# A change to a kernel

A Trainium2 kernel in Tile. Each change is traced through the code before it is run; then its result is given, and at the end why.

## The inputs

From the reference program:

~~~python
D_MODEL = 2048
BATCH = 1
SEQ = 512
DEPTH = 1
ATTN_WIDTH = D_MODEL // 2
ATTN_HEAD_DIM = 128
ATTN_HEADS = ATTN_WIDTH // ATTN_HEAD_DIM
DILATED_BRANCHES = ((128, 1), (512, 4), (2048, 16))
ROPE_THETA = 500000.0
ROPE_DIM = ATTN_HEAD_DIM // 4
HG_WIDTH = D_MODEL - ATTN_WIDTH
HG_EXPAND = 128
HG_HEADS = HG_WIDTH // HG_EXPAND
HG_CHUNK = 64
MIX_WIDTH = ATTN_WIDTH + HG_WIDTH
IN_COLS = 3 * ATTN_WIDTH + 4 * HG_WIDTH
D_FF = 4 * D_MODEL
N_MOD = 6
EPS = 1e-6
kernel_name = 'hybrid_dilated_attn_hgrn2_block'
_drawn_inputs = setup_inputs
def setup_inputs(seed: int = 0) -> dict:
    key = jax.random.key(seed)
    ks = jax.random.split(key, 20)
    f32 = jnp.float32
    nrm = lambda k, shape, scale: jax.random.normal(k, shape, f32) * scale
    gain = lambda k, shape: 1.0 + 0.05 * jax.random.normal(k, shape, f32)
    x = jax.random.normal(ks[0], (BATCH, SEQ, D_MODEL), f32)
    c = jax.random.normal(ks[1], (BATCH, D_MODEL), f32)
    positions = (jnp.arange(SEQ, dtype=jnp.int32)[None, :]
                 + jax.random.randint(ks[2], (BATCH, 1), 0, 4096, dtype=jnp.int32))
    return {
        'x': x,
        'c': c,
        'positions': positions,
        'norm1_w': gain(ks[3], (DEPTH, D_MODEL)),
        'w_ada': nrm(ks[4], (DEPTH, D_MODEL, N_MOD * D_MODEL), 0.5 * D_MODEL ** -0.5),
        'b_ada': nrm(ks[5], (DEPTH, N_MOD * D_MODEL), 0.02),
        'w_in': nrm(ks[6], (DEPTH, D_MODEL, IN_COLS), D_MODEL ** -0.5),
        'q_norm_w': gain(ks[7], (DEPTH, ATTN_HEAD_DIM)),
        'k_norm_w': gain(ks[8], (DEPTH, ATTN_HEAD_DIM)),
        'attn_out_norm_w': gain(ks[9], (DEPTH, ATTN_WIDTH)),
        'hg_lb_logits': nrm(ks[10], (DEPTH + 1, HG_WIDTH), 0.5),
        'hg_norm_w': gain(ks[11], (DEPTH, HG_EXPAND)),
        'w_out': nrm(ks[12], (DEPTH, MIX_WIDTH, D_MODEL), MIX_WIDTH ** -0.5),
        'norm2_w': gain(ks[13], (DEPTH, D_MODEL)),
        'w_ff1': nrm(ks[14], (DEPTH, D_MODEL, D_FF), D_MODEL ** -0.5),
        'w_ff2': nrm(ks[15], (DEPTH, D_FF, D_MODEL), D_FF ** -0.5),
    }
def setup_inputs(seed=0):
    import zlib
    import numpy as np
    out = dict(_drawn_inputs(seed))
    spreads = {}
    factors = {'norm1_w': 4.863,
     'q_norm_w': 8.0,
     'k_norm_w': 8.0,
     'attn_out_norm_w': 31.162,
     'hg_lb_logits': 7.483,
     'hg_norm_w': 7.366,
     'norm2_w': 8.0}
    for name, (base, spread) in spreads.items():
        noise = np.random.default_rng([zlib.crc32(name.encode()), seed]).standard_normal(out[name].shape)
        drawn = base * np.exp(spread * noise) if base else spread * noise
        out[name] = __import__('jax').numpy.asarray(drawn.astype(out[name].dtype))
    for name, factor in factors.items():
        out[name] = (out[name] * factor).astype(out[name].dtype)
    return out
~~~

## The kernel

This version passes the check below. Parts that the changes do not touch are left out, as marked.

~~~python
from contextlib import ExitStack
import concourse.bass as bass
import concourse.tile as tile
from concourse import mybir
from concourse._compat import with_exitstack
from concourse.masks import make_identity
F32 = mybir.dt.float32
F32R = mybir.dt.float32r
I32 = mybir.dt.int32
AF = mybir.ActivationFunctionType
ALU = mybir.AluOpType
AX = mybir.AxisListType
P = 128
D = 2048
S = 512
NK = D // P
NT = S // P
AH = 8
HH = 8
DH = 128
FF = 4 * D
EPS = 1e-6
MAGIC = 12582912.0
# ... lines 24 to 27 left out
NLEV = 6
QS = float(DH) ** -0.5
def _split(nc, pool, src, n=512, eng=None, scale=None):
    hi = pool.tile([P, 512], F32R, name="whi", tag="whi")[:, 0:n]
    lo = pool.tile([P, 512], F32R, name="wlo", tag="wlo")[:, 0:n]
    if scale is None:
        nc.scalar.copy(hi, src)
        _split.low = (eng or nc.vector).tensor_tensor(lo, src, hi.bitcast(F32), op=ALU.subtract)
    else:
        nc.scalar.activation(hi, src, AF.Copy, scale=scale)
        _split.low = nc.vector.scalar_tensor_tensor(lo, src, scale, hi.bitcast(F32), op0=ALU.mult, op1=ALU.subtract)
    return hi, lo
@with_exitstack
def hybrid_block(ctx, tc, x, c, positions, norm1_w, w_ada, b_ada, w_in, q_norm_w, k_norm_w,
# ... lines 42 to 48 left out
    win_v = w_in[0].rearrange("(k p) n -> p k n", p=P)
# ... lines 50 to 52 left out
    const = ctx.enter_context(tc.tile_pool(name="const", bufs=1))
    pw = ctx.enter_context(ExitStack())
    wr = pw.enter_context(tc.tile_pool(name="wr", bufs=4))
    pa = ctx.enter_context(ExitStack())
    ca = pa.enter_context(tc.tile_pool(name="ca", bufs=1))
    dr = ctx.enter_context(tc.tile_pool(name="dr", bufs=1, space=bass.MemoryType.DRAM))
    ps = ctx.enter_context(tc.tile_pool(name="ps", bufs=4, space=bass.MemoryType.PSUM))
    def bank(name, tag="bg"):
        return ps.tile([P, 512], F32, name=name, tag=tag)
    ident = const.tile([P, P], F32, name="ident")
    make_identity(nc, ident)
    mhalf = const.tile([P, 32], F32, name="mhalf")
    pool.memset(mhalf, -0.5)
    sc = const.tile([P, NK], F32, name="sc")
    dve.memset(sc, 0.0)
    act.activation(sc, sc, AF.Sigmoid)
    crow = ca.tile([P, P], F32, name="crow", tag="rows")
# ... lines 70 to 74 left out
    n1c = const.tile([P, NK], F32, name="n1c")
    dve.tensor_copy(n1c, ps_c[:, NK:2 * NK])
    bcol = const.tile([P, 96], F32, name="bcol")
# ... lines 78 to 80 left out
    rows = ca.tile([P, P], F32, name="rows", tag="rows")
    pool.memset(rows, 0.0)
    posi = ca.tile([NT, P], I32, name="posi")
# ... lines 84 to 88 left out
    cols = const.tile([P, 48], F32, name="cols")
    n2c, aoc, hgc, posc = cols[:, 0:16], cols[:, 16:24], cols[:, 40:41], cols[:, 44:48]
    rw = ca.tile([P, 2, 32], F32, name="rw")
    wcol = ca.tile([P, 2], F32, name="wcol")
# ... lines 93 to 96 left out
    lnc_sb = ca.tile([P, 512], F32, name="lnc_sb")
    pool.dma_start(lnc_sb, lnc)
    hgm = ca.tile([P, NLEV, 32], F32, name="hgm")
    pool.dma_start(hgm, hgmask.rearrange("p (l t) -> p l t", t=32))
    ifq = ca.tile([P, 16], F32, name="ifq")
    pool.dma_start(ifq, inv_freq.broadcast_to([P, 16]))
    asked, marks = [None], []
    def gemv(view, vec, col0, n=512, early=False):
        accs = [(work("acc") if early else gv.tile([P, 512], F32, name="acc"))[:, 0:n] for _ in range(2)]
        nk = 512 // n
        for k0 in range(0, NK, nk):
            raw = slot("araw") if early else gv.tile([P, 512], F32, name="araw", bufs=4)
# ... lines 109 to 120 left out
    def run_all(g):
        for _ in g:
            pass
        return gemv.acc
    def to_cols(accs, dst):
        nb = accs[0].shape[1] // P
        parts = 1 if nb == 4 else 2
        if parts == 1:
            dve.tensor_tensor(accs[0], accs[0], accs[1], op=ALU.add)
        yield
        pc = bank("pc")
        for j in range(nb):
            for u in range(parts):
                c = (j * parts + u) * P
                pe.transpose(pc[:, c:c + P], accs[u][:, j * P:(j + 1) * P], ident)
        for j in range(nb):
            c = pc[:, j * parts * P:(j + 1) * parts * P]
            act.activation(c, c, AF.Copy, accum_out=dst[:, j:j + 1])
    g1c = const.tile([P, NK], F32, name="g1c")
    s1c = const.tile([P, NK], F32, name="s1c")
    g2c = const.tile([P, NK], F32, name="g2c")
    s2c = const.tile([P, NK], F32, name="s2c")
    gcol = const.tile([P, NK], F32, name="gcol")
    def mod_cols(kind, b, dst, nw, n=512, early=False):
        for _ in gemv(ada_v, sc, kind * D + b * n, n, early):
            yield
        nb = n // P
        d = dst[:, b * nb:(b + 1) * nb]
        yield from to_cols(gemv.acc, d)
        dve.tensor_tensor(d, d, bcol[:, kind * NK + b * nb:kind * NK + (b + 1) * nb], op=ALU.add)
        if nw is not None:
            mod_cols.last = dve.scalar_tensor_tensor(d, d, 1.0, nw[:, b * nb:(b + 1) * nb], op0=ALU.add, op1=ALU.mult)
        yield
    def mod_rows(kind, dst, lag=3):
        col = gcol
        for b in range(4):
            yield from mod_cols(kind, b, col, None)
        for _ in range(lag):
            yield
        pr = bank("pr")
        pe.transpose(pr[0:NK, 0:P], col, ident)
        row = work("row")
        act.copy(row[0:NK, 0:P], pr[0:NK, 0:P])
        nc.sync.dma_start(dst.rearrange("o (r p) -> (o r) p", p=P), row[0:NK, 0:P])
        yield
    evacuated = []
    def load_w(view, k0, c0, n=512, eng=None, ahead=True, raws=None, behind=False, cast_behind=False, gain=None):
        with tc.high_priority() if ahead else ExitStack():
            raw = wr.tile([P, 2, n], F32, name="wraw", tag="raw", bufs=4)
            with tc.issue_after(marks[-3].ins) if behind else ExitStack():
                nc.sync.dma_start(raw, view[:, k0:k0 + 2, c0:c0 + n])
            if raws is not None:
                raws[:] = [raw[:, 0], raw[:, 1]]
            with tc.issue_after(evacuated[0].ins) if cast_behind and evacuated else ExitStack():
                return [_split(nc, wr, raw[:, j], n, eng if j else None, None if gain is None else gain[:, k0 + j:k0 + j + 1])
                        for j in range(2)]
    def tok_mm(banks, hi, lo, whi, wlo, first, last):
        for ti in range(NT):
            ts = slice(ti * P, (ti + 1) * P)
            pe.matmul(banks[ti], lhsT=hi[:, ts], rhs=whi, start=first, stop=False)
            pe.matmul(banks[ti], lhsT=hi[:, ts], rhs=wlo, start=False, stop=False)
            pe.matmul(banks[ti], lhsT=lo[:, ts], rhs=whi, start=False, stop=last)
    def ch_mm(banks, hi, lo, whi, wlo, first, last):
        for j in range(len(banks)):
            js = slice(j * P, (j + 1) * P)
            pe.matmul(banks[j], lhsT=whi[:, js], rhs=hi, start=first, stop=False)
            pe.matmul(banks[j], lhsT=whi[:, js], rhs=lo, start=False, stop=False)
            pe.matmul(banks[j], lhsT=wlo[:, js], rhs=hi, start=False, stop=last)
    def rstd_of(dst, ss, n, inv_n):
        dve.tensor_scalar(dst, ss, inv_n, EPS, op0=ALU.mult, op1=ALU.add)
        pool.tensor_tensor(dst, dst, mhalf[:, 0:n], op=ALU.pow)
    io = pa.enter_context(tc.tile_pool(name="io", bufs=30))
    pk = ctx.enter_context(ExitStack())
    gv = pk.enter_context(tc.tile_pool(name="gv", bufs=2))
    wk = pk.enter_context(tc.tile_pool(name="wk", bufs=8))
    atp = pk.enter_context(tc.tile_pool(name="atp", bufs=1))
    sm = pk.enter_context(tc.tile_pool(name="sm", bufs=4))
    edge = ctx.enter_context(tc.tile_pool(name="edge", bufs=1, side="right"))
    edge.tile([P, 24], F32, name="edge_pad")
    ph1 = ctx.enter_context(ExitStack())
    ph0 = ctx.enter_context(ExitStack())
    hp1 = ph1.enter_context(tc.tile_pool(name="hp1", bufs=1, side="right"))
    hp0 = ph0.enter_context(tc.tile_pool(name="hp0", bufs=1, side="right"))
    def slot(name, dt=F32):
        return io.tile([P, 512], dt, name=name, tag="io")
    def work(name, dt=F32):
        return wk.tile([P, 512], dt, name=name, tag="wk")
    def pair(i):
        return [(hp0, hp1)[i % 2].tile([P, S], F32R, name=f"{c}{i}", tag=f"{c}{i}") for c in ("hi", "lo")]
    def split_to(hl, src):
        act.copy(hl[0], src)
        dve.tensor_tensor(hl[1], src, hl[0].bitcast(F32), op=ALU.subtract)
# ... lines 213 to 215 left out
    def first_groups(c_f, c_q, before, after):
        bt = [bank("prj", tag="mm") for _ in range(4)]
        bc = [bank("prc") for _ in range(2)]
        for k0 in range(0, NK, 2):
            before(k0)
            wt = load_w(win_v, k0, c_f, ahead=False, gain=g1c)
            wc = load_w(win_v, k0, c_q, 256, None, ahead=False, gain=g1c)
            for j in range(2):
                k = k0 + j
                ch_mm(bt, hhi[k], hlo[k], *wt[j], k == 0, k == NK - 1)
                ch_mm(bc, hhi[k], hlo[k], *wc[j], k == 0, k == NK - 1)
            after(k0)
        return bt, bc
    shift_done, behind = set(), []
    def shift_gen(b):
        yield from mod_cols(0, b, s1c, None, 512, True)
        shift_done.add(b)
    def shift_block(k0):
        behind.extend((k0, k0 + 1))
        for _ in range(8):
            bg_step()
        while k0 == NK - 2 and len(shift_done) < 4:
            bg_step()
        for k in [k for k in behind if k // 4 in shift_done]:
            shifted(k)
            behind.remove(k)
    def shifted(k):
        for d in (hhi[k], xnT[k]):
            act.activation(d, xnT[k], AF.Identity, scale=g1c[:, k:k + 1], bias=s1c[:, k:k + 1])
        dve.tensor_tensor(hlo[k], xnT[k], hhi[k].bitcast(F32), op=ALU.subtract)
    bgw = []
    def bg_step():
        while bgw:
            try:
                return next(bgw[0])
            except StopIteration:
                bgw.pop(0)
    tasks = []
    def tick(n=1):
        for _ in range(n):
            while tasks:
                try:
                    next(tasks[0])
                    break
                except StopIteration:
                    tasks.pop(0)
    owed = [0.0]
    def project(c0, mm, rate=1.85, after=None):
        banks = [bank("prj", tag="mm") for _ in range(4)]
        for k0 in range(0, NK, 2):
# ... lines 266 to 280 left out
    def split_mix():
        if len(mixp) == NK or mix[korder[len(mixp)]] is None:
            return False
        mixp.append(pair(len(mixp)))
        split_to(mixp[-1], mix[korder[len(mixp) - 1]])
        return True
    def split_early(k):
        if k >= 8 and len(mixp) < k - 1:
            split_mix()
    def evac(banks, name):
        ts = []
        for ti in range(NT):
            t = slot(name)
            with tc.high_priority():
                evacuated[:] = [act.copy(t, banks[ti])]
            ts.append(t)
        return ts
    def qk_norm(ts, i, rs):
        for ti in range(NT):
            jk = wk.tile([P, 512], F32, name="jk", tag="ev", bufs=2)
# ... lines 301 to 305 left out
            r = sm.tile([P, 4, 4, 16], F32, name="rot", bufs=2)
# ... lines 307 to 322 left out
    def qk(c0, name, i):
        ts = evac(project(c0, tok_mm), name)
        rs = sm.tile([P, NT, 4], F32, name=f"rs{i}", bufs=2)
        bgw.insert(0, qk_norm(ts, i, rs))
        return ts if i else (ts, rs)
    def attention(qr, ks, vs):
        qs, rsq = qr
        place = {3: (0, 0), 2: (1, 0), 0: (1, 384), 1: (2, 0)}
        def heads_t(h):
            tT = []
            for i, src in enumerate((qs, ks)):
                pt = bank("ptq")
                for ti in range(NT):
                    pe.transpose(pt[:, ti * P:(ti + 1) * P], src[ti][:, h * DH:(h + 1) * DH], ident)
                t = work("qT")
                act.activation(t, pt, AF.Copy, scale=wcol[:, i:i + 1])
                tT.append(t)
            return tT
        def scores(h, qT, kT):
            lsum = sm.tile([P, NT], F32, name="lsum")
            m = sm.tile([P, NT], F32, name="m")
# ... lines 344 to 373 left out
        def values(h, p_sb, lsum):
            hs = slice(h * DH, (h + 1) * DH)
            po = bank("po")
            for ti in range(NT):
                b, o = place[ti]
                for sj in range(ti + 1):
                    pe.matmul(po[:, ti * P:(ti + 1) * P], lhsT=p_sb[b][:, o + sj * P:o + (sj + 1) * P],
                              rhs=vs[sj][:, hs], start=sj == 0, stop=sj == ti)
            dve.reciprocal(lsum, lsum)
            for ti in range(NT):
                dve.tensor_scalar(qs[ti][:, hs], po[:, ti * P:(ti + 1) * P], lsum[:, ti:ti + 1], None, op0=ALU.mult)
# ... lines 385 to 400 left out
    def attention_norm(aos):
        ssa = sm.tile([P, NT, 2], F32, name="ssa", bufs=1)
        ra = sm.tile([P, NT], F32, name="ra", bufs=1)
        for ti in range(NT):
            for u in range(2):
                jk = wk.tile([P, 512], F32, name="jk", tag="ev", bufs=2)
                act.activation(jk, aos[u][ti], AF.Square, accum_out=ssa[:, ti, u:u + 1])
        dve.tensor_reduce(ra, ssa, axis=AX.X, op=ALU.add)
# ... lines 409 to 413 left out
    def attention_out(aos):
        for u in range(2):
            for h in range(4):
                to_mix(u * 4 + h, aos[u], slice(h * DH, (h + 1) * DH), aoc[:, u * 4 + h:u * 4 + h + 1])
                yield
    def to_mix(k, src, hs, wcol):
        pt = bank("ptm")
        for ti in range(NT):
            pe.transpose(pt[:, ti * P:(ti + 1) * P], src[ti][:, hs], ident)
        mix[k] = slot("mix")
        act.activation(mix[k], pt, AF.Identity, scale=wcol)
    at_bufs = []
    def forget(hd, src, f, bias=0.0):
        act.activation(f, src, AF.Sigmoid, bias=bias)
        dve.tensor_scalar(f, f, omlb[:, hd:hd + 1], lb[:, hd:hd + 1], op0=ALU.mult, op1=ALU.add)
    def hgrn_q(ht):
# ... lines 430 to 436 left out
        for q in qs:
            sg = wk.tile([P, 512], F32, name="sg", tag="ev", bufs=2)
# ... lines 439 to 442 left out
    def blocks32(dst, lhs, rhs):
        for b in range(16):
            r0 = (b % 4) * 32
            bs = slice(b * 32, b * 32 + 32)
            pe.matmul(dst[r0:r0 + 32, (b // 4) * 32:(b // 4) * 32 + 32], lhsT=lhs[:, bs], rhs=rhs[:, bs],
                      start=True, stop=True)
    def hgrn_head(h, f, q, vs, ss, lead):
        hs = slice(h * DH, (h + 1) * DH)
        AT = at_bufs[h % 2]
        far_sb = atp.tile([P, 6, P], F32, name="far_sb")
# ... lines 453 to 455 left out
        near = sm.tile([P, 4, 32], F32, name="near", bufs=2)
        def level(L):
            with tc.high_priority(offset=400):
                return level_ops(L)
# ... lines 460 to 476 left out
        def masked(src, l0, nl):
            mt = work("mt")[:, 0:nl * P].rearrange("p (l b t) -> p l b t", l=nl, t=32)
            for l in range(nl):
                dve.tensor_tensor(mt[:, l], src[:, l], hgm[:, l0 + l:l0 + l + 1].broadcast_to([P, 4, 32]), op=ALU.mult)
            if nl == 4:
                dve.tensor_tensor(mt[:, 0:2], mt[:, 0:2], mt[:, 2:4], op=ALU.add)
            return mt
# ... lines 484 to 536 left out
        for u in range(2):
            pe.matmul(pE[:, u * 256:(u + 1) * 256], lhsT=z256[:, u * P:(u + 1) * P], rhs=z256[:, 256:512], start=True, stop=True)
        act.copy(far_sb[:, 2:6].rearrange("p b t -> p (b t)"), pE)
        yield
        if h == 2:
            yield
        tile_of = {(i, i): AT[:, i] for i in range(4)}
        for i, at in enumerate(((0, 1), (2, 3), (0, 2), (0, 3), (1, 2), (1, 3))):
            tile_of[at] = far_sb[:, i]
        po = bank("pho")
        for ti in range(NT):
            for sj in range(ti + 1):
                pe.matmul(po[:, ti * P:(ti + 1) * P], lhsT=tile_of[(sj, ti)], rhs=vs[sj][:, hs],
                          start=sj == 0, stop=sj == ti)
        act.copy(f, po)
        for ti in range(NT):
            t = slice(ti * P, (ti + 1) * P)
            act.activation(q[:, t], f[:, t], AF.Square, accum_out=ss[:, h, ti:ti + 1])
        yield
    def hgrn(fs, qs, vs, rs, lead=0):
        ss = sm.tile([P, 4, NT], F32, name="hss", bufs=2)
        for h in range(4):
            yield from hgrn_head(h, fs[h], qs[h], vs, ss, 0 if h else lead)
        rstd_of(rs.rearrange("p t h -> p (t h)"), ss.rearrange("p t h -> p (t h)"), 16, 1.0 / DH)
    def hg_gate(ht):
        gb = project(6144 + ht * 512, tok_mm, after=split_early if ht else None)
        gs = []
        for ti in range(NT):
            g = slot("gg")
            with tc.high_priority():
                evacuated[:] = [act.copy(g, gb[ti])]
            gs.append(g)
        for g in gs:
            sg = wk.tile([P, 512], F32, name="sg", tag="ev", bufs=2)
            act.activation(sg, g, AF.Tanh, scale=0.5)
            dve.tensor_scalar(sg, sg, 0.5, 0.5, op0=ALU.mult, op1=ALU.add)
            dve.tensor_tensor(g, g, sg, op=ALU.mult)
        return gs
    def hg_out(ht, gs, os_, rs):
        def normed(h):
            hs = slice(h * DH, (h + 1) * DH)
            for ti in range(NT):
                dve.scalar_tensor_tensor(gs[ti][:, hs], os_[h][:, ti * P:(ti + 1) * P], rs[:, h, ti:ti + 1],
                                         gs[ti][:, hs], op0=ALU.mult, op1=ALU.mult)
        def turned(h):
            to_mix(8 + ht * 4 + h, gs, slice(h * DH, (h + 1) * DH), hgc)
# ... lines 583 to 602 left out
    gate1 = dr.tile([1, D], F32, name="gate1")
    gate2 = dr.tile([1, D], F32, name="gate2")
# ... lines 605 to 608 left out
    for i in range(2):
        at = ca.tile([P, 4, P], F32, name=f"AT{i}")
        pool.memset(at, 0.0)
        at_bufs.append(at)
    def keep(banks, name, scale=1.0):
        ts = []
        for b in banks:
            t = slot(name)
            act.activation(t, b, AF.Copy, scale=scale)
            ts.append(t)
        return ts
    def shift_through(col0):
        yield from gemv(win_v, s1c, col0, early=col0 < 4096 + 512)
        col = sm.tile([P, 8], F32, name="scol", bufs=2)
        yield from to_cols(gemv.acc, col[:, 0:4])
        for h in range(4):
            if col0 == 3072:
                dve.tensor_scalar(col[:, 4 + h:5 + h], col[:, h:h + 1], QS, None, op0=ALU.mult)
                sg = wk.tile([P, 512], F32, name="sg", tag="ev", bufs=2)
                act.activation(sg, hq0[h], AF.Sigmoid, scale=1.0 / QS, bias=col[:, h:h + 1])
                dve.scalar_tensor_tensor(hq0[h], hq0[h], col[:, 4 + h:5 + h], sg, op0=ALU.add, op1=ALU.mult)
            else:
                f, hd = ((f0, h), (f1, 4 + h))[(col0 - 4096) // 512]
                forget(hd, f[h], f[h], col[:, h:h + 1])
        yield
    def first_stage(c_f, c_q):
        order = mybir.EngineType
        with tc.manual_schedule(engines={order.PE, order.SP, order.Activation, order.DVE}):
            return first_steps(c_f, c_q)
    def first_steps(c_f, c_q):
        scz = slot("scz").rearrange("p (k m) -> p k m", m=32)
        rbc = work("rbc")
        pool.memset(scz, 0.0)
        xs = [[slot("xs") for _ in range(4)] for _ in range(NT)]
        ssx = sm.tile([P, NT, 4], F32, name="ssx", bufs=1)
        rx = sm.tile([P, NT], F32, name="rx", bufs=1)
        xT, raws, wraws, accs, parts = [], {}, {}, {}, {}
        on_pe = (0, 1, 3, 5)
        def fetch_block(b):
            raws[b] = []
            for p in range(8):
                raw = gv.tile([P, 512], F32, name="araw", bufs=4) if p % 4 == 3 else slot("araw")
                raw = raw.rearrange("p (k n) -> p k n", n=256)
                asked[0] = nc.sync.dma_start(raw, ada_v[:, 2 * p:2 * p + 2, D + b * 256:D + (b + 1) * 256])
                raws[b].append(raw)
        def fetch_pair(k0):
            wraws[k0] = []
            for c, n in ((c_f, 512), (c_q, 256)):
                raw = wr.tile([P, 2, n], F32, name="wraw", tag="raw", bufs=4)
                asked[0] = nc.sync.dma_start(raw, win_v[:, k0:k0 + 2, c:c + n])
                wraws[k0].append(raw)
        def split_w(k):
            parts[k] = [_split(nc, wr, raw[:, k % 2], raw.shape[2], None, g1c[:, k:k + 1]) for raw in wraws[k - k % 2]]
        def split_x(ks):
            for k in ks:
                hl = pair(k)
                hhi.append(hl[0])
                hlo.append(hl[1])
                split_to(hl, xT[k])
        def squares(q):
            for ti in range(NT):
                jk = work("jk")
                with tc.issue_after(sc_ready.ins), tc.issue_after(sig_ready.ins):
                    if ti == NT - 1:
                        dve.tensor_tensor_reduce(jk, xs[ti][q], xs[ti][q], op0=ALU.mult, op1=ALU.add, scale=1.0, scalar=0.0,
                                                 accum_out=ssx[:, ti, q:q + 1])
                    else:
                        act.activation(jk, xs[ti][q], AF.Square, accum_out=ssx[:, ti, q:q + 1])
        def turn_x(q):
            for j in range(4):
                pt = bank("ptx", tag="mm")
                for ti in range(NT):
                    pe.transpose(pt[:, ti * P:(ti + 1) * P], xs[ti][q][:, j * P:(j + 1) * P], ident)
                t = slot("xT")
                dve.tensor_copy(t, pt)
                xT.append(t)
        def summed(b, rounds):
            if b not in accs:
                accs[b] = bank("gp")
            for r in rounds:
                for j in range(4):
                    k = 4 * r + j
                    pe.matmul(accs[b][32 * j:32 * j + 32, 0:256], lhsT=scz[:, k], rhs=raws[b][k // 2][:, k % 2],
                              start=r == 0, stop=r == 3)
        def summed_out(b):
            t = work("acc")[:, 0:256]
            act.copy(t, accs[b][:, 0:256])
            pc = bank("pc")
            for j in range(2):
                pe.transpose(pc[:, j * P:(j + 1) * P], t[:, j * P:(j + 1) * P], ident)
            dve.tensor_reduce(g1c[:, 2 * b:2 * b + 2], pc[:, 0:256].rearrange("p (j a m) -> p j a m", j=2, m=32)[:, :, :, 0],
                              axis=AX.X, op=ALU.add)
            finish_scale(b)
        def finish_scale(b):
            d = g1c[:, 2 * b:2 * b + 2]
            dve.tensor_tensor(d, d, bcol[:, NK + 2 * b:NK + 2 * b + 2], op=ALU.add)
            mod_cols.last = dve.scalar_tensor_tensor(d, d, 1.0, n1c[:, 2 * b:2 * b + 2], op0=ALU.add, op1=ALU.mult)
        def gathered(b):
            accs[b] = [work("acc")[:, 0:256] for _ in range(2)]
            for k in range(NK):
                raw, acc = raws[b][k // 2][:, k % 2], accs[b][k % 2]
                if k < 2:
                    dve.tensor_scalar(acc, raw, sc[:, k:k + 1], None, op0=ALU.mult)
                else:
                    dve.scalar_tensor_tensor(acc, raw, sc[:, k:k + 1], acc, op0=ALU.mult, op1=ALU.add)
        def gathered_out(b):
            for _ in to_cols(accs[b], g1c[:, 2 * b:2 * b + 2]):
                pass
            finish_scale(b)
        def token_scale():
            pr = bank("prow")
            for ti in range(NT):
                pe.transpose(pr[:, ti * P:(ti + 1) * P], rx[:, ti:ti + 1].broadcast_to([P, P]), ident)
            act.copy(rbc, pr)
        def scale_x(ks):
            for k in ks:
                dve.tensor_tensor(xT[k], xT[k], rbc, op=ALU.mult)
        for q in range(4):
            for ti in range(NT):
                asked[0] = nc.sync.dma_start(xs[ti][q], x_t[:, ti, q * 512:(q + 1) * 512])
        for q in range(4):
            squares(q)
            turn_x(q)
            if q == 0:
                dve.tensor_copy(scz[:, :, 0], sc)
                fetch_block(0)
                fetch_pair(0)
            if q:
                split_x((2 * q - 2, 2 * q - 1))
        fetch_block(1)
        fetch_pair(2)
        summed(0, range(4))
        summed_out(0)
        split_w(0)
        dve.tensor_reduce(rx, ssx, axis=AX.X, op=ALU.add)
        rstd_of(rx, rx, NT, 1.0 / D)
        split_w(1)
        fetch_block(2)
        bt = [bank("prj", tag="mm") for _ in range(4)]
        bc = [bank("prc") for _ in range(2)]
        def dense(k, between=None):
            fine, coarse = parts.pop(k)
            first, last = k == 0, k == NK - 1
            for n, (hs, w) in enumerate(((hhi, 0), (hlo, 0), (hhi, 1))):
                for banks, ws in ((bt, fine), (bc, coarse)):
                    for j in range(len(banks)):
                        pe.matmul(banks[j], lhsT=ws[w][:, j * P:(j + 1) * P], rhs=hs[k], start=first and n == 0,
                                  stop=last and n == 2)
                if n == 1 and between:
                    between()
        def next_scale(b):
            if b in on_pe:
                summed_out(b)
            elif b < 8:
                gathered_out(b)
        for k0 in range(0, NK, 2):
            b = k0 // 2 + 1
            if k0 + 4 < NK:
                fetch_pair(k0 + 4)
            if b + 2 < 8:
                fetch_block(b + 2)
            if 2 * b + 4 < NK:
                split_x((2 * b + 4, 2 * b + 5))
            if b < 8 and b not in on_pe:
                gathered(b)
            dense(k0)
            if b in on_pe:
                summed(b, range(4))
            if k0 == 0:
                token_scale()
            elif k0 < NK - 2 and b in on_pe:
                scale_x(range(k0, k0 + 4))
            elif k0 == NK - 2:
                scale_x((0, 1, 2, 3))
            dense(k0 + 1, lambda: next_scale(b))
            for k in (k0 + 2, k0 + 3):
                if k < NK:
                    split_w(k)
        scale_x(range(12, NK))
        xnT[:] = xT
        for _ in range(16):
            bg_step()
        return bt, bc, rbc
    def staggered(a, b, n_a, n_b):
        for g, n in ((a, n_a), (b, n_b)):
            for _ in range(n):
                next(g)
                yield
        yield from a
        yield from b
    bgw.append(staggered(shift_through(4096), shift_through(3072), NK + 1, 6))
    xnT = []
    bt, bc, rbc = first_stage(4096, 3072)
    f0 = keep(bt, "f")
    hq0 = keep(bc, "gq", QS)
    for t in f0 + hq0:
        pool.tensor_tensor(t, t, rbc, op=ALU.mult)
    with tc.issue_after(mod_cols.last.ins):
        posf = ca.tile([NT, P], F32, name="posf")
        dve.tensor_copy(posf, posi)
        ps_v = bank("ps_v")
        pe.transpose(ps_v[:, 0:P], rows, ident)
        pe.transpose(ps_v[:, P:P + NT], posf, ident[0:NT, 0:NT])
        dve.tensor_copy(cols[:, 0:41], ps_v[:, 0:41])
        dve.tensor_copy(posc, ps_v[:, P:P + NT])
        lbm = ca.tile([P, 8], F32, name="lbm")
        lbe = ca.tile([P, 16], F32, name="lbe")
        lb = ca.tile([P, 8], F32, name="lb")
        omlb = ca.tile([P, 8], F32, name="omlb")
# ... lines 818 to 826 left out
        rot_w = ca.tile([P, 2, 4, NT, 16], F32, name="rot_w")
        cosT, sinT = (work(n)[:, 0:NT * 16].rearrange("p (t f) -> p t f", f=16) for n in ("cosT", "sinT"))
        rp = work("rp")
        ang, rem, half, co = (rp[:, i * 64:(i + 1) * 64] for i in range(4))
        for ti in range(NT):
# ... lines 832 to 855 left out
        for i in range(2):
            for j, (tab, h) in enumerate(((cosT, 0), (sinT, 1), (cosT, 1), (sinT, 0))):
                w = rw[:, i:i + 1, h * 16:(h + 1) * 16].broadcast_to([P, NT, 16])
                pool.tensor_tensor(rot_w[:, i, j], tab, w, op=ALU.mult)
    bt, bc = first_groups(4096 + 512, 3072 + 256, lambda k0: None, shift_block)
    f1 = keep(bt, "f")
    hq0 += keep(bc, "gq", QS)
    for t in f1 + hq0[2:]:
        pool.tensor_tensor(t, t, rbc, op=ALU.mult)
    later.insert(0, shift_through(4096 + 512))
    ordered = ctx.enter_context(ExitStack())
    ordered.enter_context(tc.manual_schedule(engines={mybir.EngineType.PE}))
    hrs = [sm.tile([P, 4, NT], F32, name=f"hrs{i}", bufs=1) for i in range(2)]
# ... lines 869 to 871 left out
    bgw[:] = later
    tasks.append(hgrn(f0, hq0, hv0, hrs[0], 3))
    q0 = qk(0, "aq", 0)
    k0_ = qk(1024, "ak", 1)
# ... lines 876 to 878 left out
    hv1 = evac(project(5120 + 512, tok_mm), "gi")
    tasks.append(hgrn(f1, hq1, hv1, hrs[1]))
    q1 = qk(512, "aq", 0)
    k1 = qk(1024 + 512, "ak", 1)
# ... lines 883 to 885 left out
    tasks.append(attention_norm((q0[0], q1[0])))
    tasks.append(hg_out(0, gs, f0, hrs[0]))
    tasks.append(attention_out((q0[0], q1[0])))
    gs = hg_gate(1)
    tasks.append(hg_out(1, gs, f1, hrs[1]))
    while bgw:
        bg_step()
    def project_out(q, rate, after):
        banks = [bank("prj", tag="bg" if q % 2 and i < 2 else "mm") for i in range(4)]
        for i0 in range(0, NK, 2):
            for j, (whi, wlo) in enumerate(load_w(wout_v, korder[i0], q * 512, cast_behind=q == 0 and i0 == 2)):
                i = i0 + j
                while q == 0 and len(mixp) <= i:
                    if not split_mix():
                        tick()
                while q == 0 and split_mix():
                    pass
                tok_mm(banks, *mixp[i], whi, wlo, i == 0, i == NK - 1)
                tick(2 if q == 0 and i < 10 else 1)
                owed[0] += rate
                while owed[0] >= 1.0:
# ... lines 907 to 910 left out
    def nothing(i):
        pass
# ... lines 913 to 917 left out
    up = pw.enter_context(tc.tile_pool(name="up", bufs=1))
    xr = pw.enter_context(tc.tile_pool(name="xr", bufs=4))
    up_ = ctx.enter_context(ExitStack())
    gp = up_.enter_context(tc.tile_pool(name="gp", bufs=1))
    x1p = up_.enter_context(tc.tile_pool(name="x1p", bufs=1))
    gv = up_.enter_context(tc.tile_pool(name="gv2", bufs=2))
    wk = gv
    gate1_bc = gp.tile([P, D], F32, name="gate1_bc", tag="gate")
    for q in range(4):
        qs_ = slice(q * 512, (q + 1) * 512)
        nc.sync.dma_start(gate1_bc[:, qs_], gate1[:, qs_].broadcast_to([P, 512]))
    bgw.append(mod_rows(5, gate2, 7))
    x1 = [[x1p.tile([P, 512], F32, name=f"x1_{ti}_{q}") for q in range(4)] for ti in range(NT)]
    x1d = dr.tile([S, D], F32, name="x1d").rearrange("(t p) d -> p t d", p=P)
    ss2 = const.tile([P, NT, 4], F32, name="ss2")
    r2 = const.tile([P, NT], F32, name="r2")
    uT = [up.tile([P, S], F32, name=f"u{k}") for k in range(NK)]
    h2 = [None] * NK
    def x1_transposed(q, tag):
        for _ in range(3 if q < 3 else 2):
            yield
        for j in range(4):
            k = q * 4 + j
            pt = bank("pt2", tag=tag)
            for ti in range(NT):
                pe.transpose(pt[:, ti * P:(ti + 1) * P], x1[ti][q][:, j * P:(j + 1) * P], ident)
            act.activation(uT[k], pt, AF.Copy, scale=g2c[:, k:k + 1])
            yield
    def u_split(k):
        if k < 12:
            h2[k] = pair(k)
            split_to(h2[k], uT[k])
    def residual(q, banks):
        qs_ = slice(q * 512, (q + 1) * 512)
        with tc.high_priority():
            for ti in (2, 3, 0, 1) if q % 2 else range(NT):
                act.copy(x1[ti][q], banks[ti])
        for ti in range(NT):
            t = x1[ti][q]
            dve.tensor_tensor(t, t, gate1_bc[:, qs_], op=ALU.mult)
            dve.tensor_tensor(t, t, xin[ti], op=ALU.add)
            act.activation(xin[ti], t, AF.Square, accum_out=ss2[:, ti, q:q + 1])
            pool.dma_start(x1d[:, ti, qs_], t)
    for q in range(4):
        xin = []
        for ti in range(NT):
            t = xr.tile([P, 512], F32, name="xin", tag="x")
# ... lines 965 to 972 left out
    dve.tensor_reduce(r2, ss2, axis=AX.X, op=ALU.add)
    rstd_of(r2, r2, NT, 1.0 / D)
    def first_hidden():
        banks = [bank("f1") for _ in range(4)]
        accs = [gv.tile([P, 512], F32, name="acc") for _ in range(2)]
        rbc = gv.tile([P, 512], F32, name="rbc", bufs=1)
        raws = []
        for k0 in range(0, NK, 2):
# ... lines 981 to 1003 left out
        for j in range(4):
            r = xr.tile([P, 512], F32, name="relu", tag="x")
            dve.tensor_tensor(r, banks[j], rbc, op=ALU.mult)
            act.activation(r, r, AF.Relu, bias=bias[:, j:j + 1])
            yield r
    def h2_finish(k, rbc):
        dve.tensor_tensor(uT[k], uT[k], rbc, op=ALU.mult)
        act.activation(h2[k][0], uT[k], AF.Identity, bias=s2c[:, k:k + 1])
        act.activation(uT[k], uT[k], AF.Identity, bias=s2c[:, k:k + 1])
        dve.tensor_tensor(h2[k][1], uT[k], h2[k][0].bitcast(F32), op=ALU.subtract)
    def hidden(g):
        banks = [bank("f1", tag="mm" if g % 2 else "bg") for _ in range(4)]
        for k0 in range(0, NK, 2):
            for j, (whi, wlo) in enumerate(load_w(ff1_v, k0, g * 512)):
                k = k0 + j
                ch_mm(banks, *h2[k], whi, wlo, k == 0, k == NK - 1)
                if 2 <= k < 14:
                    tick()
        for j in range(4):
            r = xr.tile([P, 512], F32, name="relu", tag="x")
            act.activation(r, banks[j], AF.Relu)
            yield r
    NG = FF // 512
    FORMS = 7
    PLAIN = 4
    KG = 4
    def forms_in_dram(name, n, forms=FORMS):
        return [dr.tile([n * forms * P, 512], F32, name=f"{name}_{c}d").rearrange("(g i p) n -> g i p n", i=forms, p=P)
                for c in ("hi", "lo")]
    fparts, hparts = forms_in_dram("f", NG), forms_in_dram("h", KG, 8)
    def split_out(fs, a, b, stage, in_place, dst, behind=None):
        hi = stage()[:, 0:b - a]
        lo = fs[:, a:b].bitcast(F32R) if in_place else stage()[:, 0:b - a]
        act.copy(hi, fs[:, a:b])
        dve.tensor_tensor(lo, fs[:, a:b], hi.bitcast(F32), op=ALU.subtract)
        with tc.issue_after(behind[-1].ins) if behind else ExitStack():
            for d, t in zip(dst, (hi, lo)):
                pool.dma_start(d.rearrange("i p n -> p i n"), t.rearrange("p i a t -> p i (a t)").bitcast(F32))
    def make_forms(fs, dst, g, stage, in_place=False, behind=None):
        a21, a11, a22, a12, s1, s2, s4 = (fs[:, i] for i in range(FORMS))
        dve.tensor_tensor(s1, a21, a22, op=ALU.add)
        dve.tensor_tensor(a21, a11, a21, op=ALU.subtract)
        dve.tensor_tensor(s2, s1, a11, op=ALU.subtract)
        dve.tensor_tensor(s4, a12, s2, op=ALU.subtract)
        yield
        for a, b in ((0, 2), (2, 4), (4, 6), (6, 7)):
            split_out(fs, a, b, stage, in_place, [d[g, a:b] for d in dst], behind)
            yield
    def block(fs, j):
        return fs[:, j % 2 * 2:j % 2 * 2 + 2, j // 2]
    def halves(t):
        return t.rearrange("p (s t) -> p s t", t=256)
    def plain_forms():
        return stg.tile([P, FORMS, 2, 256], F32, name="fs", bufs=1)
    def plain_stage():
        return stg.tile([P, 2, 2, 256], F32R, name="part", bufs=5)
    def input_forms(u):
        xf = stg.tile([P, 4, 2, 256], F32, name="xf", bufs=1)
# ... lines 1062 to 1075 left out
    sm2 = const.tile([P, 4], F32, name="f1bias")
    st_ = ctx.enter_context(ExitStack())
    for g in range(PLAIN):
        rs = list(hidden(g) if g else first_hidden())
        if g == 0:
            up_.close()
            stg = st_.enter_context(tc.tile_pool(name="stg", bufs=1, reuse_waits="tile"))
# ... lines 1083 to 1096 left out
    for n, b in (("raw12", 4), ("spl3", 1), ("s15", 1), ("raw22", 4), ("spl1", 1), ("spl2", 1), ("s67", 1), ("raw21", 4),
                 ("fs2", 1), ("stA", 3), ("raw11", 4), ("spl0", 1), ("stB", 1), ("fp", 4)):
        pools[n] = ctx.enter_context(tc.tile_pool(name=n, bufs=b, reuse_waits="tile"))
        if n[0:2] in ("s1", "s6"):
            for i in n[1:3]:
                for t in range(2):
                    s_[int(i), t] = pools[n].tile([P, 512], F32, name=f"s{i}{t}")
# ... lines 1104 to 1107 left out
    NC = NG // KG
    def operand(src, c, i):
        if src is hparts and i in (4, 2):
# ... lines 1111 to 1113 left out
        for h in range(0, KG, 2):
            for o, d, n in zip(out_, src, "hl"):
                t = pools["fp"].tile([P, 2, 2, 256], F32R, name=f"F{n}")
# ... lines 1117 to 1122 left out
    def weights(view, g0, c0, order):
        w = {}
        second = ((1, 1), (0, 1)) if order[1] == 3 else ((0, 1), (1, 1))
        with tc.high_priority():
            for e, n in ((0, 0), *second, (1, 0)):
                for u in range(KG):
                    w[u, e, n] = raw = pools[f"raw{e + 1}{n + 1}"].tile([P, 2, 512], F32, name="raw2")
                    nc.sync.dma_start(raw, view[:, g0 + u, e, :, c0 + n * 512:c0 + (n + 1) * 512])
        return w
    split_done, cast_done, loads = [], [], []
    def sum_of(dst, a, b, first, tie):
        with tc.issue_after(split_done[7 if first else -2].ins) if first or tie else ExitStack():
            dve.tensor_tensor(dst, a, b, op=ALU.subtract)
    def part(i, u, w, first, tie):
# ... lines 1137 to 1146 left out
        hi = pools[f"spl{u}"].tile([P, 2, 512], F32R, name="vhi")
        lo = pools[f"spl{u}"].tile([P, 2, 512], F32R, name="vlo")
        cast_done.append(act.copy(hi, src))
        split_done.append(dve.tensor_tensor(lo, src, hi.bitcast(F32), op=ALU.subtract))
        return hi, lo
    def product(i, src, c, ws, tag, by_tile, nxt):
        banks = [bank("f2", tag=tag) for _ in range(2)]
        fh, fl = operand(src, c, i)
        ahead = []
        def mm(u, whi, wlo, ts_):
            for a in range(2):
                for t in ts_:
                    ts = slice(t * P, (t + 1) * P)
                    first, end = u + a == 0, u + a == KG
                    pe.matmul(banks[t], lhsT=fh[u][a][:, ts], rhs=whi[:, a], start=first, stop=False)
                    pe.matmul(banks[t], lhsT=fh[u][a][:, ts], rhs=wlo[:, a], start=False, stop=False)
                    pe.matmul(banks[t], lhsT=fl[u][a][:, ts], rhs=whi[:, a], start=False, stop=end)
# ... lines 1164 to 1176 left out
    def stage():
        staged[0] += 1
        return pools["stB" if staged[0] % 4 == 0 else "stA"].tile([P, 2, 2, 256], F32R, name="part2")
    def turn(b, n, cs):
        fs = pools["fs2"].tile([P, FORMS, 2, 256], F32, name="fs2")
# ... lines 1182 to 1210 left out
    def turned(*a):
        tasks.append(turn(*a))
        while len(tasks) > 1:
            tick()
        tick()
    def after(cs):
        return {1: cs[5], 5: cs[6], 6: cs[1], 7: cs[7]}
    def gated(y, q, r, n, t):
        d = sums[r, n, t]
        dve.tensor_tensor(y, y, gates[q][:, n], op=ALU.mult)
        dve.tensor_tensor(d, d, y, op=ALU.add)
    def place(q, r, n, t):
        return slice(2 - 2 * r + t, 3 - 2 * r + t), slice(q * 1024 + n * 512, q * 1024 + (n + 1) * 512)
    def residual_in(q):
        if not gates:
            t = pools["fs2"].tile([P, FORMS, 2, 256], F32, name="gate2", tag="fs2")
            gates.extend(t[:, 2 * i:2 * i + 2].rearrange("p i a t -> p i (a t)") for i in range(2))
        act.dma_start(gates[q], gate2[:, q * 1024:(q + 1) * 1024].rearrange("o (n c) -> o n c", n=2)
                      .broadcast_to([P, 2, 512]))
        yield
        for (r, n, t), d in sums.items():
            ti, cs = place(q, r, n, t)
            act.dma_start(d, x1d[:, ti, cs].rearrange("p o n -> p (o n)"))
            yield
    def store(q, r, n, t):
        ti, cs = place(q, r, n, t)
        nc.sync.dma_start(o_t[:, ti, cs].rearrange("p o n -> p (o n)"), sums[r, n, t])
    def finish(q, i, t, b):
        A = {j: accs7[j, t] for j in order}
# ... lines 1240 to 1264 left out
    def part_of(item):
        stage_, blk, j, i = item
        if j == 0:
            part_of.w = weights(ff1_s, 0, blk * 1024, order_of(item)) if stage_ == 1 else \
                weights(ff2_s, blk[1] * KG, blk[0] * 1024, order)
        w, first = part_of.w, blk == PLAIN // 2
        def call(u):
            with tc.high_priority() if first and j < 2 else ExitStack():
                return part(i, u, w, first, stage_ == 1)
        return call
    def order_of(item):
        return first_order if item[1] == PLAIN // 2 else order
# ... lines 1277 to 1283 left out
    for item, following in zip(items, items[1:] + [None]):
# ... lines 1285 to 1288 left out
        if item == (2, (0, 0), 0, 1):
# ... lines 1290 to 1292 left out
            late = ctx.enter_context(tc.tile_pool(name="late", bufs=1, side="right", reuse_waits="tile"))
            accs7 = {(i, t): late.tile([P, 512], F32, name=f"a{i}{t}") for i in (3, 4, 2) for t in range(2)}
            accs7 |= {(i, t): ts[t] for i, ts in after(cs).items() for t in range(2)}
            sums = {(r, n, t): late.tile([P, 512], F32, name=f"d{r}{n}{t}")
# ... lines 1297 to 1330 left out
_INS = ['x', 'c', 'positions', 'norm1_w', 'w_ada', 'b_ada', 'w_in', 'q_norm_w', 'k_norm_w', 'attn_out_norm_w',
        'hg_lb_logits', 'hg_norm_w', 'w_out', 'norm2_w', 'w_ff1', 'w_ff2']
_OUTS = [((1, S, D), 'float32')]
def _constants():
# ... lines 1335 to 1352 left out
    return {"lnc": lnc, "hgmask": np.tile(m, (4, 1)), "inv_freq": inv}
def _program(arrays):
    import concourse.bacc as bacc
    nc = bacc.Bacc("TRN2", target_bir_lowering=False, num_devices=1)
    args = [nc.dram_tensor(n, a.shape, mybir.dt.from_np(a.dtype), kind="ExternalInput").ap()
            for n, a in arrays.items()]
    args.append(nc.dram_tensor("out_0_dram", _OUTS[0][0], F32, kind="ExternalOutput").ap())
    with tile.TileContext(nc, schedule_with_timeline_sim=True) as tc:
        hybrid_block(tc, *args)
    return nc
def kernel(**inputs):
    import numpy as np
    from concourse.bass_utils import run_bass_kernel_spmd
    arrays = {f"in_{n}_dram": np.ascontiguousarray(inputs[n]) for n in _INS}
    arrays.update({f"in_{n}_dram": np.ascontiguousarray(a) for n, a in _constants().items()})
    nc = _program(arrays)
    r = run_bass_kernel_spmd(nc, [arrays], core_ids=[0])
    return r.results[0]["out_0_dram"]
~~~

## The check

Each version is built for the chip and then run in the instruction-level simulator with its race detector on. The run must end, and the outputs must be finite and agree with the reference within bounds. A version can fail by a data race, a semaphore race, a deadlock, NaN or inf, wrong values, a read of memory that it has not written, or a refusal by the build. The simulator fills memory that was never written with NaN and refuses most reads of bytes that still belong to an earlier tile. Tile gives a tile its slot at its first write; tiles of one tag take their slots in the order in which the code first writes them, while other ready work may be reordered; a deadlock over slots is found when the kernel is built. The race detector takes semaphore waits and drains, with what follows from them, as order. Queue order serves between TensorE's matmuls and transposes, except in the row-tile case below; on another engine it does not order a compute instruction's write after an earlier compute instruction's read, whatever the distance. It also counts as data races, when nothing orders them, two engines on one PSUM bank and 32-partition quadrant, reads included; two matmuls from different row tiles of one tiling mode into one bank and quadrant; and two Pool instructions in which different Q7 cores both read or both write the same 16 partitions, the cores being counted from each operand's start partition. A wait on an engine's compute instruction covers its earlier compute instructions. Most reads of SBUF or PSUM bytes last written under another tensor's name are refused, padding included.

## Change 1, to the kernel above

~~~diff
--- before.py
+++ after.py
@@ -637,12 +637,11 @@
             return first_steps(c_f, c_q)
     def first_steps(c_f, c_q):
         scz = slot("scz").rearrange("p (k m) -> p k m", m=32)
-        rbc = work("rbc")
         pool.memset(scz, 0.0)
         xs = [[slot("xs") for _ in range(4)] for _ in range(NT)]
         ssx = sm.tile([P, NT, 4], F32, name="ssx", bufs=1)
         rx = sm.tile([P, NT], F32, name="rx", bufs=1)
-        xT, raws, wraws, accs, parts = [], {}, {}, {}, {}
+        raws, wraws, accs, parts = {}, {}, {}, {}
         on_pe = (0, 1, 3, 5)
         def fetch_block(b):
             raws[b] = []
@@ -655,7 +654,7 @@
             wraws[k0] = []
             for c, n in ((c_f, 512), (c_q, 256)):
                 raw = wr.tile([P, 2, n], F32, name="wraw", tag="raw", bufs=4)
-                asked[0] = nc.sync.dma_start(raw, win_v[:, k0:k0 + 2, c:c + n])
+                (pool if k0 > 2 else nc.sync).dma_start(raw, win_v[:, k0:k0 + 2, c:c + n])
                 wraws[k0].append(raw)
         def split_w(k):
             parts[k] = [_split(nc, wr, raw[:, k % 2], raw.shape[2], None, g1c[:, k:k + 1]) for raw in wraws[k - k % 2]]
@@ -664,7 +663,7 @@
                 hl = pair(k)
                 hhi.append(hl[0])
                 hlo.append(hl[1])
-                split_to(hl, xT[k])
+                split_to(hl, xnT[k])
         def squares(q):
             for ti in range(NT):
                 jk = work("jk")
@@ -674,14 +673,19 @@
                                                  accum_out=ssx[:, ti, q:q + 1])
                     else:
                         act.activation(jk, xs[ti][q], AF.Square, accum_out=ssx[:, ti, q:q + 1])
-        def turn_x(q):
-            for j in range(4):
-                pt = bank("ptx", tag="mm")
-                for ti in range(NT):
-                    pe.transpose(pt[:, ti * P:(ti + 1) * P], xs[ti][q][:, j * P:(j + 1) * P], ident)
-                t = slot("xT")
-                dve.tensor_copy(t, pt)
-                xT.append(t)
+        def scale_x(q, on_act):
+            for ti in range(NT):
+                if ti in on_act:
+                    act.activation(xs[ti][q], xs[ti][q], AF.Copy, scale=rx[:, ti:ti + 1])
+                else:
+                    dve.tensor_scalar(xs[ti][q], xs[ti][q], rx[:, ti:ti + 1], None, op0=ALU.mult)
+        def turn_x(q, j, tag="bg"):
+            pt = bank("ptx", tag=tag)
+            for ti in range(NT):
+                pe.transpose(pt[:, ti * P:(ti + 1) * P], xs[ti][q][:, j * P:(j + 1) * P], ident)
+            t = slot("xnT")
+            (dve.tensor_copy if q == 1 else act.copy)(t, pt)
+            xnT.append(t)
         def summed(b, rounds):
             if b not in accs:
                 accs[b] = bank("gp")
@@ -715,35 +719,36 @@
             for _ in to_cols(accs[b], g1c[:, 2 * b:2 * b + 2]):
                 pass
             finish_scale(b)
-        def token_scale():
-            pr = bank("prow")
-            for ti in range(NT):
-                pe.transpose(pr[:, ti * P:(ti + 1) * P], rx[:, ti:ti + 1].broadcast_to([P, P]), ident)
-            act.copy(rbc, pr)
-        def scale_x(ks):
-            for k in ks:
-                dve.tensor_tensor(xT[k], xT[k], rbc, op=ALU.mult)
         for q in range(4):
             for ti in range(NT):
                 asked[0] = nc.sync.dma_start(xs[ti][q], x_t[:, ti, q * 512:(q + 1) * 512])
         for q in range(4):
             squares(q)
-            turn_x(q)
             if q == 0:
                 dve.tensor_copy(scz[:, :, 0], sc)
-                fetch_block(0)
-                fetch_pair(0)
-            if q:
-                split_x((2 * q - 2, 2 * q - 1))
+        dve.tensor_reduce(rx, ssx, axis=AX.X, op=ALU.add)
+        rstd_of(rx, rx, NT, 1.0 / D)
+        fetch_block(0)
+        fetch_pair(0)
+        scale_x(0, (0, 1))
+        summed(0, (0, 1))
+        turn_x(0, 0, "mm")
+        turn_x(0, 1, "mm")
+        split_x((0,))
+        scale_x(1, ())
+        summed(0, (2, 3))
+        summed_out(0)
+        turn_x(0, 2, "mm")
+        turn_x(0, 3, "mm")
         fetch_block(1)
         fetch_pair(2)
-        summed(0, range(4))
-        summed_out(0)
+        for j in range(4):
+            turn_x(1, j, "mm")
         split_w(0)
-        dve.tensor_reduce(rx, ssx, axis=AX.X, op=ALU.add)
-        rstd_of(rx, rx, NT, 1.0 / D)
+        split_x((1,))
         split_w(1)
         fetch_block(2)
+        split_x((2, 3))
         bt = [bank("prj", tag="mm") for _ in range(4)]
         bc = [bank("prc") for _ in range(2)]
         def dense(k, between=None):
@@ -763,32 +768,32 @@
                 gathered_out(b)
         for k0 in range(0, NK, 2):
             b = k0 // 2 + 1
+            if b + 2 < 8:
+                fetch_block(b + 2)
             if k0 + 4 < NK:
                 fetch_pair(k0 + 4)
-            if b + 2 < 8:
-                fetch_block(b + 2)
-            if 2 * b + 4 < NK:
-                split_x((2 * b + 4, 2 * b + 5))
+            if k0 in (0, 4):
+                scale_x(2 + k0 // 4, range(NT))
+            if 0 < k0 < NK - 2:
+                split_x((k0 + 2, k0 + 3))
             if b < 8 and b not in on_pe:
                 gathered(b)
             dense(k0)
             if b in on_pe:
                 summed(b, range(4))
-            if k0 == 0:
-                token_scale()
-            elif k0 < NK - 2 and b in on_pe:
-                scale_x(range(k0, k0 + 4))
-            elif k0 == NK - 2:
-                scale_x((0, 1, 2, 3))
+            if k0 in (2, 6):
+                turn_x(2 + k0 // 6, 0)
+                turn_x(2 + k0 // 6, 1)
             dense(k0 + 1, lambda: next_scale(b))
+            if k0 in (2, 6):
+                turn_x(2 + k0 // 6, 2)
+                turn_x(2 + k0 // 6, 3)
             for k in (k0 + 2, k0 + 3):
                 if k < NK:
                     split_w(k)
-        scale_x(range(12, NK))
-        xnT[:] = xT
         for _ in range(16):
             bg_step()
-        return bt, bc, rbc
+        return bt, bc
     def staggered(a, b, n_a, n_b):
         for g, n in ((a, n_a), (b, n_b)):
             for _ in range(n):
@@ -798,11 +803,9 @@
         yield from b
     bgw.append(staggered(shift_through(4096), shift_through(3072), NK + 1, 6))
     xnT = []
-    bt, bc, rbc = first_stage(4096, 3072)
+    bt, bc = first_stage(4096, 3072)
     f0 = keep(bt, "f")
     hq0 = keep(bc, "gq", QS)
-    for t in f0 + hq0:
-        pool.tensor_tensor(t, t, rbc, op=ALU.mult)
     with tc.issue_after(mod_cols.last.ins):
         posf = ca.tile([NT, P], F32, name="posf")
         dve.tensor_copy(posf, posi)
@@ -860,8 +863,6 @@
     bt, bc = first_groups(4096 + 512, 3072 + 256, lambda k0: None, shift_block)
     f1 = keep(bt, "f")
     hq0 += keep(bc, "gq", QS)
-    for t in f1 + hq0[2:]:
-        pool.tensor_tensor(t, t, rbc, op=ALU.mult)
     later.insert(0, shift_through(4096 + 512))
     ordered = ctx.enter_context(ExitStack())
     ordered.enter_context(tc.manual_schedule(engines={mybir.EngineType.PE}))
~~~

### Trace

1. The hunks, in order.
   - `rbc = work("rbc")` and the `xT` list go (tag wk).
   - `fetch_pair` issues on the Pool queue for k0 > 2 and no longer sets `asked[0]` (tag raw, 4 slots).
   - `split_x` reads `xnT[k]`.
   - New `scale_x(q, on_act)` scales `xs[ti][q]` in place by `rx`. `turn_x(q, j, tag)` turns one 128-channel block into a bank and copies it to an io slot.
   - `token_scale` and the old `scale_x` go.
   - The prologue computes `rx` first, then turns only q = 0 and 1.
   - In the loop, `fetch_block(b + 2)` comes before `fetch_pair`; q = 2 is turned at k0 = 2 and q = 3 at k0 = 6, in bg banks.
   - The return value and the Pool multiplications of f0, hq0 and f1 by `rbc` go.

2. Does the arithmetic still hold? `hhi` and `hlo` used to be splits of unscaled x, with the token factor applied after the product. Now `xs` is multiplied by `rx[:, ti:ti+1]`, with tokens on partitions, before the transpose. Both products of the first stage and `first_groups` therefore carry the factor already. `shifted` reads a scaled `xnT` in both versions. Removing all three uses of `rbc` is consistent.

3. Are the split indices complete? The prologue splits 0, 1, 2 and 3. The loop splits (k0+2, k0+3) for k0 = 2 to 12: 4,5; then 6,7; up to 14,15. `2 + k0 // 6` is 2 at k0 = 2 and 3 at k0 = 6. `split_x((8, 9))` runs at k0 = 6 after q = 2, and `split_x((12, 13))` at k0 = 10 after q = 3. Every index exists and follows its writer.

4. Is `rx` written before it is read? `squares` fills `ssx[:, ti, q:q+1]` for all 16 entries, then come `tensor_reduce` and `rstd_of`, then `scale_x`. The Pool `pow` touches only SBUF. Tile orders the DVE, Pool and ACT steps. The operands are legal: `_split` already uses AF.Copy with a [P,1] scale, and `tensor_scalar` takes a [P,1] operand.

5. Can the pair loads block? The raw tag has four slots: pairs 0 and 2 fill them. Pair 4 at k0 = 0 needs pair 0, released by `split_w(0)` and `split_w(1)` just before. Pair 6 at k0 = 2 needs pair 2, released by `split_w(2)` and `split_w(3)` at the end of trip 0. A Pool DMA is legal here: no transpose. This closes.

6. PSUM in the prologue: tag mm has four banks and tag bg four. `summed(0, ...)` holds one bg bank while `ptx` banks use mm. `turn_x` copies release their banks before `bt` takes all four mm banks. `bc` then holds two bg banks for the whole loop, leaving two for `ptx`, `gp` and `pc`.

7. The io pool has `bufs=30` under one tag. Its first-write order is counted by hand. A block has eight pieces; p = 3 and 7 go to `gv`, so it takes six io slots.
   - scz 1, xs 16: 17 live.
   - Block 0: 23.
   - xnT 0 to 3: 27. Block 0 is released after `summed(0, (2, 3))` and the four q = 0 tiles after `turn_x(0, 3)`: 17.
   - Block 1: 23. xnT 4 to 7: 27, and after xs q = 1 is released, 23.
   - Block 2: 29.
   
   The prologue fits.

8. Trip k0 = 0, b = 1. `fetch_block(3)` wants six slots with 29 live. One is free; the rest come from block 1, read by `summed(1, range(4))` after `dense(0)`. Neither needs block 3, so it proceeds. Live afterwards: scz 1, xs 8 (q = 2, 3), xnT 8, block 2 6, block 3 6 = 29.

9. Trip k0 = 2, b = 2. `fetch_block(4)` is written first. It takes block 2's slots as `gathered(2)` reads them on DVE. Live: scz 1, xs 8, xnT 8, block 3 6, block 4 6 = 29. After `dense(2)`, `turn_x(2, 0)` takes slot 30. `turn_x(2, 1)` needs a 31st. Which of the 30 can be released first?
   - scz: read again by `summed(3)` and `summed(5)`.
   - xs of q = 2: all four are read by `turn_x(2, 3)`.
   - xs of q = 3: read at k0 = 6.
   - xnT 0 to 8: read again by `shifted` later.
   - block 3: read by `summed(3)` at k0 = 4.
   - block 4: read by `gathered(4)` at k0 = 6.

   Only the xs of q = 2 could come in this trip.

10. Could PE run ahead to the transposes of j = 3 while the copy of j = 1 waits? PE order is manual: transposes of j = 1, `dense(3)` with `gathered_out(2)` inside, then j = 2 and 3. Two bg banks are free of `bc`. j = 1 holds one, because its `act.copy(t, pt)` has no slot. `bank("pc")` takes the other, and its readers are `act.activation(c, c, AF.Copy, accum_out=...)`, behind the blocked copy in the manual ACT order. `ptx` of j = 2 then has no bank. Even if ACT could read `pc` first, j = 2 would hold that bank waiting for its own io slot, and j = 3 would have none. The xs tiles are never released.

11. Could block 4 yield its place to the xnT tiles? Tiles of one tag are first written in code order, and `fetch_block(b + 2)` stands before `turn_x`. Block 3 was already held. The cycle is: the copy of xnT[9] waits for a slot, the slot waits for the transposes of j = 3, these wait for banks, and the banks wait for ACT. Nothing in the bypassed order breaks it.

12. Does the old count meet the same limit? There, all four quarters were turned with only block 0 fetched: 23 plus 4 at most. The loop then created no io tile except the blocks, so it stayed at 29. The limit of 30 is met without overrun, which confirms the method of counting. The four extra tiles beside two held blocks are new.

13. Parts of gemv are left out, but no background step runs before the loop ends, so they cannot return a slot. Lines 213 to 215 could only add holders. Steps 2 to 6 leave no race or wrong value ahead of this. The forecast is a slot deadlock found when the kernel is built, at `turn_x(2, 1)` of trip k0 = 2, on any schedule that keeps the manual orders.

Verdict before the run: it deadlocks (chance of passing: 4 in 100).

### Result

The version deadlocked.

~~~text
DeadlockException: Deadlock detected!
Tile wraw_690 (needed by I-691, InstDMACopy from kernel.py::657) is waiting for a slot of tag 'raw' of pool 'wr' (bufs=4); all of that tag's slots are held by wraw_454, wraw_456, wraw_555, wraw_557.
Tile xnT_615 (needed by I-616, InstTensorCopy from kernel.py::687) is waiting for a slot of tag 'io' of pool 'io' (bufs=30); all of that tag's slots are held by araw_438, araw_440, araw_442, araw_446, araw_448, araw_450, araw_539, araw_541, araw_543, araw_547, araw_549, araw_551, scz_183, xnT_293, xnT_300, xnT_331, xnT_338, xnT_365, xnT_372, xnT_379, xnT_386, xnT_608, xs_187, xs_188, xs_191, xs_192, xs_195, xs_196, xs_199, xs_200.
Tile ptx_644 (needed by I-645, InstMatmult from kernel.py::685) is waiting for a slot of tag 'bg' of pool 'ps' (bufs=4); all of that tag's slots are held by pc_629, prc_436, prc_437, ptx_610.
If the tiles on a line above must be live at the same time, raise bufs= for their tag or give some of them another tag.
  line 1369, in kernel: nc = _program(arrays)
  line 1361, in _program: with tile.TileContext(nc, schedule_with_timeline_sim=True) as tc:
~~~

## Trying a fix

Step 9 already found this: `xnT_615` is the tile of `turn_x(2, 1)`, and the 30 holders of `io` are the 12 `araw` tiles of blocks 3 and 4, scz, 8 xs and 9 xnT. `ptx_644` and `wraw_690` wait behind it. Trip k0 = 6 has the same excess, so the block request must follow both turns.

~~~diff
--- before.py
+++ after.py
@@ -769,6 +769,4 @@
         for k0 in range(0, NK, 2):
             b = k0 // 2 + 1
-            if b + 2 < 8:
-                fetch_block(b + 2)
             if k0 + 4 < NK:
                 fetch_pair(k0 + 4)
@@ -789,4 +787,6 @@
                 turn_x(2 + k0 // 6, 2)
                 turn_x(2 + k0 // 6, 3)
+            if b + 2 < 8:
+                fetch_block(b + 2)
             for k in (k0 + 2, k0 + 3):
                 if k < NK:
~~~

At k0 = 2, `gathered(2)` leaves scz 1, xs 8, xnT 8 and block 3's 6, that is 23; four xnT make 27, the spent xs leave 23, and block 4 makes 29. At k0 = 6 the counts are the same. Each block is still requested one trip before its use, and two bg banks can now turn over. The remaining risk is a later fault behind this one, in the background steps after the loop or in left-out lines. Chance of passing: 84 in 100.

The patched version passed the check.

The run confirms the count and shows no fault behind it; the patched version was not run on a chip. The patch cures the fault and gives up requesting each block at the head of its trip, also in the trips that turn nothing. "must follow both turns" is too strong: a larger `bufs` on `io`, if SBUF has room, would be another cure, untested. "one trip before its use" is wrong: trip b requests block b + 2, two trips ahead.

## Why change 1 failed

The rule that decides is that tiles of one tag get their slots in written order, and a slot is free again only after the last use of its tile. Before the change, all four quarters were turned before `fetch_block(1)`, and the loop created no `io` tile except the blocks, so no turned tile had to find a slot beside two held blocks.

On a chip. The build stops while the instructions are being ordered, so no program exists and nothing reaches a chip.

The trace in hindsight. The forecast was right. Steps 7 to 10 decided it and hold: 29 live tiles before `turn_x(2, 0)`, no slot for `turn_x(2, 1)`, and no `bg` bank for j = 2. Step 13 rested on a guess about left-out lines, "could only add holders", which the full list of holders makes harmless. The message settles the doubt of step 10: `pc` was held while the copy waited.

To carry over. When tile creation is moved into a loop that prefetches tiles of the same tag, count the tag's live tiles at each new creation in written order. Include the prefetched blocks, and check whether the instructions that would free a slot wait, through a bank or an engine's order, for the blocked copy.
